# A change to a kernel

A Trainium2 kernel in raw Bass. Each change is traced through the code before it is run; then its result is given, and at the end why.

## The inputs

From the reference program:

~~~python
D_MODEL = 1024
BATCH = 1
SEQ = 512
DEPTH = 2
DEC_BATCH = 8
DEC_SEQ = 1
PAST_LEN = 4096
PAGE_SIZE = 128
N_BRANCH = 4
BR_WIDTH = D_MODEL // N_BRANCH
HEAD_DIM = 64
N_HEADS = BR_WIDTH // HEAD_DIM
RW_H = N_HEADS
RET_H = N_HEADS
GDN_H = N_HEADS
HG_H = N_HEADS
RW_LORA_W = D_MODEL // 16
RW_LORA_A = D_MODEL // 16
RW_LORA_G = D_MODEL // 8
RW_COLS = 3 * BR_WIDTH + RW_LORA_W + RW_LORA_A + RW_LORA_G
RW_GN_EPS = 64e-5
RET_COLS = 4 * BR_WIDTH
ROPE_BASE = 10000.0
GDN_CONV = 4
GDN_CONV_CH = 3 * BR_WIDTH
GDN_COLS = 4 * BR_WIDTH + 2 * GDN_H
HG_COLS = 4 * BR_WIDTH
GATE_COLS = N_BRANCH * D_MODEL
OFF_RET = RW_COLS
OFF_GDN = OFF_RET + RET_COLS
OFF_HG = OFF_GDN + GDN_COLS
OFF_GATE = OFF_HG + HG_COLS
IN_COLS = OFF_GATE + GATE_COLS
D_FF = ((8 * D_MODEL + 3 * 256 - 1) // (3 * 256)) * 256
CHUNK = 64
NORM_EPS = 1e-6
kernel_name = 'hybrid_rwkv7_retnet_gdn_hgrn2_step'
~~~

The reference program's inputs, by name, type and shape:

~~~text
x_prompt: float32 [1, 512, 1024]
x_sample: float32 [8, 1, 1024]
c_prompt: float32 [1, 1024]
c_sample: float32 [8, 1024]
state_rwkv: float32 [2, 8, 4, 64, 64]
state_rwkv_shift: float32 [2, 8, 1, 1024]
state_ret: float32 [2, 8, 4, 64, 64]
state_gdn: float32 [2, 8, 4, 64, 64]
state_gdn_conv: float32 [2, 8, 3, 768]
state_hgrn: float32 [2, 8, 4, 64, 64]
ada_w: float32 [2, 1024, 6144]
ada_b: float32 [2, 6144]
norm_mix_w: float32 [2, 1024]
w_in: float32 [2, 1024, 8200]
rw_mu: float32 [2, 1024]
rw_w0: float32 [2, 256]
rw_w2: float32 [2, 64, 256]
rw_a0: float32 [2, 256]
rw_a2: float32 [2, 64, 256]
rw_g2: float32 [2, 128, 256]
rw_k_k: float32 [2, 256]
rw_k_a: float32 [2, 256]
rw_r_k: float32 [2, 4, 64]
rw_ln_w: float32 [2, 256]
rw_ln_b: float32 [2, 256]
gdn_conv_w: float32 [2, 4, 768]
gdn_a_log: float32 [2, 4]
gdn_dt_bias: float32 [2, 4]
gdn_norm_w: float32 [2, 64]
hg_lb_logits: float32 [2, 256]
hg_norm_w: float32 [2, 256]
w_branch: float32 [2, 4, 256, 1024]
w_out: float32 [2, 1024, 1024]
norm_ffn_w: float32 [2, 1024]
w_gate_up: float32 [2, 1024, 5632]
w_down: float32 [2, 2816, 1024]
final_norm_w: float32 [1024]
~~~

## The kernel

This version passes the check below. Parts that the changes do not touch are left out, as marked.

~~~python
from contextlib import ExitStack
import numpy as np
import concourse.bass as bass
from concourse import mybir
F32 = mybir.dt.float32
F32R = mybir.dt.float32r
U8 = mybir.dt.uint8
ALU = mybir.AluOpType
ACT = mybir.ActivationFunctionType
AX_X = mybir.AxisListType.X
P128 = 128
D = 1024
KT = D // P128
SEQ, DEC = 512, 8
TT = SEQ + DEC
HALF = TT // 2
DEPTH = 2
HD = 64
CH = 128
NC = SEQ // CH
# ... lines 21 to 24 left out
LEVELS = 7
NSLOT = 8
HG, RW, GD, RT = range(4)
PLACE = {RW: 0, RT: 1, GD: 2, HG: 3}
# ... lines 29 to 44 left out
N_RET = 4 * CH + 2 * CH + 2 * CH
# ... lines 46 to 52 stand in the diff
    def gates(n):
        return [("gate", n, m) for m in range(KT)]
# ... lines 55 to 61 stand in the diff
        for i in range(stages):
# ... lines 63 to 66 left out
    tiles = [("ada", m) for m in range(N_ADA_FIRST)]
    for kind, n, m in plan_layer():
        if kind == "ada":
            tiles += [("ada", m + j) for j in range(ADA_STEP)]
# ... lines 71 to 76 left out
class Count:
    def __init__(self):
        self.n = {}
    def next(self, sem):
        self.n[sem.num] = self.n.get(sem.num, 0) + 1
        return self.n[sem.num]
def build(nc, xt, wall, wbranch, wsmall, params, lora, cond, consts, masks, rope, rettab, logits, fnorm, shift,
# ... lines 84 to 86 left out
    with ctx:
        def sb(name, shape, dt=F32):
            return ctx.enter_context(nc.sbuf_tensor(name, shape, dt))
# ... lines 90 to 101 left out
        PJ = placed("PJ", at_pj, [P128, 2, 8, TT])
# ... lines 103 to 119 left out
        MK = sb("MK", [P128, LEVELS + 1, P128], U8)
# ... lines 121 to 133 left out
        GC = sb("GC", [P128, 2, NC, 2])
        CD = sb("CD", [P128, 2, NC])
# ... lines 136 to 142 stand in the diff
        WK = arena[:, 0:at_tok].rearrange("p (w t i) -> p w t i", w=NSLOT, t=2)
        TK = arena[:, at_tok:at_scores].rearrange("p (w c t i) -> p w c t i", w=3, c=NC, t=2)
        SCF = arena[:, at_scores:at_scores + 4096]
        SC = SCF.rearrange("p (k u i) -> p k u i", k=4, u=8)
        GRF = arena[:, at_scores + 4096:at_scores + 6144]
        M = GRF[:, 0:1024].rearrange("p (u i) -> p u i", u=8)
        LT = GRF[:, 1024:2048].rearrange("p (u i) -> p u i", u=8)
        SD = GRF[:, 0:1024].rearrange("p (b v) -> p b v", v=HD)
        RHS, U, ST = GRF[:, 1024:1280], GRF[:, 1280:1536], GRF[:, 1536:1792].rearrange("p (t i) -> p t i", t=2)
# ... lines 152 to 154 left out
        RTB = WK[:, 7].rearrange("p t i -> p (t i)")[:, 0:N_RET]
        mx = ctx.enter_context(nc.psum_tensor("mx", [P128, 4, 512], F32))
        gm = ctx.enter_context(nc.psum_tensor("gm", [P128, 2, 2, 512], F32))
        quad = mx[:, :, 0:HALF]
        unit8 = mx[:, 0:2, :].rearrange("p e (x i) -> p (e x) i", x=4)
        unit8b = mx[:, 2:4, :].rearrange("p e (x i) -> p (e x) i", x=4)
# ... lines 161 to 163 left out
        RK, RB, AK, MT = (SC[:, k] for k in range(4))
        GAM = AK
        def cst(name):
            a, n = CONSTS[name]
            return CN[:, a:a + n]
# ... lines 169 to 174 stand in the diff
            return x.rearrange("p (h i) -> p h i", h=2)
        def chunked(x):
# ... lines 177 to 188 stand in the diff
        layer_sems = {}
# ... lines 190 to 200 left out
        mix_done_v, mix_done_a = s["mix_done_v"], s["mix_done_a"]
        operands_v, operands_a = s["operands_v"], s["operands_a"]
        for_scalar, for_vector = s["for_scalar"], s["for_vector"]
        vector_step, scalar_step = s["vector_step"], s["scalar_step"]
        small_loaded, state_free, state_loaded = s["small_loaded"], s["state_free"], s["state_loaded"]
# ... lines 206 to 213 left out
        init_loaded, init_step, init_act, final_sq, final_sum, final_rs, final_y, y_stored = (
            ctx.enter_context(nc.semaphore(n)) for n in
# ... lines 216 to 221 left out
        with nc.Block() as blk:
            @blk.sync
            def _(sp):
# ... lines 225 to 229 left out
            def _(dve):
                count = Count()
                def step(ins):
                    ins.then_inc(init_step, 1)
                    dve.wait_ge(init_step, count.next(init_step))
# ... lines 235 to 252 left out
            def _(act):
# ... lines 254 to 258 left out
        with nc.Fori(0, DEPTH) as layer:
# ... lines 260 to 292 left out
            splits = [(i, kind) for i, (kind, _) in enumerate(wall_tiles()) if kind != "ada"]
            late = next(j for j, (_, kind) in enumerate(splits) if kind == "out")
# ... lines 295 to 300 left out
            def _(sp):
# ... lines 302 to 336 left out
            def _(pool):
# ... lines 338 to 343 left out
                for j, (i, _) in enumerate(splits):
# ... lines 345 to 349 left out
                    else:
                        pool.wait_ge(hi_made, j + 1 - late)
                    pool.tensor_tensor(ring_lo[:, i % RING], ring[:, i % RING], hi.bitcast(F32), ALU.subtract
                                       ).then_inc(parts_ready, 1)
            @blk.tensor
# ... lines 355 to 363 stand in the diff
                    pe.wait_ge(ring_full[i % RING], 16 * (i // RING + 1))
# ... lines 365 to 371 left out
                def split_tile():
                    i = used[0]
                    used[0] += 1
                    pe.wait_ge(parts_ready, count.next(parts_ready))
# ... lines 376 to 408 left out
                def ada(m0, n):
# ... lines 410 to 427 left out
                def fill(most=FILL):
                    if current[0] is None and tasks and may_begin[0] and (tasks[0][0] != "gate" or tasks[0][1] in mixed):
                        begin()
                    if current[0] is not None:
                        for _ in range(most):
                            next(current[0], None)
# ... lines 434 to 465 left out
                def scores(j, cp, kk, qq):
                    for t in range(2):
                        for ci in range(2):
                            for e in range(2):
                                c = slice(CH * (2 * cp + ci), CH * (2 * cp + ci + 1))
                                r = slice(HD * e, HD * (e + 1))
                                x = CH * (2 * t + ci)
# ... lines 473 to 503 stand in the diff
                                                start=False, stop=True)
                        ins.then_inc(mix_done_v, 1)
                        operands()
                        for t, e, u, f in heads:
# ... lines 508 to 513 stand in the diff
                                continue
                            o = mx[HD * e:HD * (e + 1), 2, P128 * t:P128 * (t + 1)]
                            if n != GD:
                                pe.matmul(o, Vh[:, f:f + HD], RK[:, u, :], start=True, stop=False,
                                          skip_group_check=True)
# ... lines 519 to 533 stand in the diff
                        for k in range(2):
                            x = (TA, TB)[j][:, 8 * k:8 * k + 8, :].rearrange("p b v -> p (b v)")
                            ins = pe.matmul(mx[:, 2 * j + k, :], cst("blocks"), x, start=True, stop=True)
                    ins.then_inc(mix_done_v, 1)
# ... lines 538 to 542 left out
                    ins.then_inc(mix_done_v, 1)
                    yield
                def rms_out():
                    operands()
                    head_sums(WK[:, 1]).then_inc(mix_done_a, 1)
                    yield
                    yield
                def hgrn():
# ... lines 551 to 555 left out
                    to_tokens(1, WK[:, 3]).then_inc(mix_done_v, 1)
                    yield
                    for cp in range(2):
                        for lv in range(LEVELS + 1):
                            operands()
# ... lines 561 to 567 stand in the diff
                            yield
                    yield from samples(HG)
                    yield from rms_out()
                def rwkv():
                    for k, t in ((0, 6), (1, 6), (2, 7)):
                        pe.wait_ge(operands_a, count.next(operands_a))
                        over_pair(lambda tt: LO[:, k, P128 * tt:P128 * (tt + 1)],
                                  lambda tt: PJ[:, 1, t, :]).then_inc(mix_done_a, 1)
                    yield
                    operands()
                    head_sums(WK[:, 4]).then_inc(mix_done_a, 1)
                    yield
                    operands()
                    head_sums(WK[:, 4]).then_inc(mix_done_v, 1)
# ... lines 582 to 584 left out
                    to_tokens(1, pj(RW, 1)).then_inc(mix_done_v, 1)
                    operands()
                    to_tokens(0, WK[:, 1]).then_inc(mix_done_v, 1)
                    yield
                    for cp in range(2):
                        operands()
                        scores(0, cp, pj(RW, 1), WK[:, 6])
                        scores(1, cp, WK[:, 1], WK[:, 6]).then_inc(mix_done_v, 1)
                        yield
                        operands()
# ... lines 595 to 601 stand in the diff
                    yield from samples(RW)
                    operands()
                    head_sums(WK[:, 3]).then_inc(mix_done_v, 1)
                    yield
                    operands()
                    head_sums(WK[:, 0]).then_inc(mix_done_a, 1)
                    yield
                    yield
                def gdn():
                    yield
                    for _ in range(2):
                        operands()
                        head_sums(WK[:, 0]).then_inc(mix_done_a, 1)
                        yield
                    operands()
                    over_pair(lambda t: CN[0:4, CONSTS["sel"][0] + P128 * t:CONSTS["sel"][0] + P128 * (t + 1)],
                              lambda t: AB[0:4, :]).then_inc(mix_done_v, 1)
                    operands()
                    over_pair(lambda t: CN[32:36, CONSTS["sel"][0] + P128 * t:CONSTS["sel"][0] + P128 * (t + 1)],
                              lambda t: AB[32:36, :]).then_inc(mix_done_v, 1)
# ... lines 622 to 624 left out
                    to_tokens(1, WK[:, 4]).then_inc(mix_done_v, 1)
                    yield
                    operands()
                    to_tokens(0, WK[:, 3]).then_inc(mix_done_v, 1)
                    yield
                    for cp in range(2):
# ... lines 631 to 635 left out
                        ins.then_inc(mix_done_v, 1)
                        yield
                        operands()
# ... lines 639 to 645 stand in the diff
                    yield from samples(GD)
                    yield from rms_out()
                def retention():
                    for j in range(2):
                        operands()
                        over_pair(lambda t: cst("rot"), lambda t: pj(RT, j)[:, t, :]).then_inc(mix_done_v, 1)
# ... lines 652 to 654 left out
                    to_tokens(1, WK[:, 3]).then_inc(mix_done_v, 1)
                    yield
                    for cp in range(2):
                        operands()
                        scores(0, cp, pj(RT, 1), pj(RT, 0)).then_inc(mix_done_v, 1)
# ... lines 660 to 668 left out
                norm_sum()
# ... lines 670 to 679 stand in the diff
                        if m == STAGES[n] - 1:
# ... lines 681 to 708 left out
            def _(act):
                count = Count()
                g = [0]
                def step(ins, sem=scalar_step):
                    ins.then_inc(sem, 1)
                    act.wait_ge(sem, count.next(sem))
                def from_vector():
                    act.wait_ge(for_scalar, count.next(for_scalar))
                def products():
                    act.wait_ge(mix_done_a, count.next(mix_done_a))
# ... lines 719 to 735 left out
                def round_weights():
                    j = rounded[0]
                    rounded[0] += 1
                    if j < len(splits):
                        wait_for_tile(act, j)
                        act.activation(w_hi[:, j % 2], ring[:, splits[j][0] % RING], ACT.Copy).then_inc(hi_made, 1)
                def samples(n):
                    act.wait_ge(state_free, n + 1)
# ... lines 744 to 752 left out
                    if n == GD:
# ... lines 754 to 759 stand in the diff
                    step(act.activation(q4(WK[:, 1]), q4(WK[:, 1]), ACT.Exp, scale=-0.5))
                    dst = pj(n, 3) if n == HG else WK[:, 2]
# ... lines 762 to 764 left out
                def hgrn():
# ... lines 766 to 781 left out
                    step(act.activation(di(0), dec(WK[:, 1]), ACT.Exp))
                    step(act.activation(WK[:, 2, :, 0:SEQ], WK[:, 0, :, 0:SEQ], ACT.Exp))
# ... lines 784 to 798 stand in the diff
                    act.wait_ge(rows_ready, 1)
# ... lines 800 to 821 left out
                    p = slice(0, SEQ)
                    step(act.activation(WK[:, 5, :, p], WK[:, 6, :, p], ACT.Exp, scale=-1.0))
# ... lines 824 to 831 stand in the diff
                    rsqrt(q4(WK[:, 0]), quad, 1.0 / HD, "gn_eps")
                    yield
                    yield
                def gdn():
# ... lines 836 to 856 left out
                    step(act.activation(WK[:, 5, :, p], WK[:, 3, :, p], ACT.Exp))
# ... lines 858 to 874 stand in the diff
                step(act.activation(NA[:, :], par("a_log")[0:4], ACT.Exp), for_vector)
# ... lines 876 to 878 left out
                gates = 0
                mixers = {HG: hgrn(), RW: rwkv(), GD: gdn(), RT: retention()}
                for kind, n, m in plan:
# ... lines 882 to 885 left out
                    elif kind == "proj":
                        src, done = large_done()
                        act.activation(h2(PJ[:, n % 2, m, :]), src, ACT.Copy).then_inc(done, 1)
                    elif kind == "beta":
                        src, done = large_done()
                        act.activation(h2(AB[:, :]), src[0:64], ACT.Copy).then_inc(done, 1)
# ... lines 892 to 919 left out
                for f in range(FT):
                    src, _ = large_done()
# ... lines 922 to 935 left out
            def _(dve):
                count = Count()
                g = [0]
                tt, ts, stt = dve.tensor_tensor, dve.tensor_scalar, dve.scalar_tensor_tensor
                MUL, ADD, SUB = ALU.mult, ALU.add, ALU.subtract
                p = slice(0, SEQ)
# ... lines 942 to 947 stand in the diff
                    dve.wait_ge(mix_done_v, count.next(mix_done_v))
# ... lines 949 to 952 left out
                def taken(ins, sem):
                    ins.then_inc(sem, 1)
                    dve.wait_ge(sem, (g[0] + 1) // 2)
# ... lines 956 to 979 left out
                def cumulate(out, src):
# ... lines 981 to 1009 stand in the diff
                            step(ts(RHS, mx[:, 0, 0:256], -1.0, None, MUL), operands_v)
                        else:
                            step(tt(RHS, TK[:, 0, c].rearrange("p t i -> p (t i)"), mx[:, 0, 0:256], SUB), operands_v)
# ... lines 1013 to 1028 stand in the diff
                        step(tt(TA, SD, dib(4), MUL))
                    step(tt(TB, i64b, dib(3), MUL), operands_v)
# ... lines 1031 to 1047 left out
                def rms_out(n, out, weight):
# ... lines 1049 to 1056 left out
                        into_y(tt(Y[:, :, :], out, pj(n, 3), MUL), True)
                    else:
# ... lines 1059 to 1064 stand in the diff
                    from_scalar()
# ... lines 1066 to 1079 left out
                    cumulate(WK[:, 0], WK[:, 1])
# ... lines 1081 to 1113 stand in the diff
                def rwkv():
# ... lines 1115 to 1139 left out
                    step(tt(WK[:, 1], WK[:, 1], WK[:, 3], MUL))
# ... lines 1141 to 1147 stand in the diff
                    yield
# ... lines 1149 to 1164 left out
                    products()
# ... lines 1166 to 1184 stand in the diff
                    step(dve.memset(DI[:, 0, 0:1], 0.0), operands_v)
# ... lines 1186 to 1198 left out
                def gdn():
# ... lines 1200 to 1232 left out
                    products()
# ... lines 1234 to 1240 stand in the diff
                    from_scalar()
# ... lines 1242 to 1251 left out
                    cols = mx[:, 0:2, :].rearrange("p t (c e x) -> p t c e x", c=NC, e=2)[:, :, :, :, 0]
# ... lines 1253 to 1277 stand in the diff
                def retention():
# ... lines 1279 to 1291 left out
                    dmat = RTB[:, 0:4 * CH].rearrange("p (x i) -> p x i", x=4)
# ... lines 1293 to 1301 left out
                    take_tokens(0, 0)
# ... lines 1303 to 1317 stand in the diff
                def modulation(m0, n):
# ... lines 1319 to 1324 left out
                def residual(m, at):
                    src, done = large_done()
                    x = X[:, m, :]
# ... lines 1328 to 1339 stand in the diff
                from_scalar()
# ... lines 1341 to 1385 left out
        with nc.Block() as blk:
            @blk.vector
            def _(dve):
# ... lines 1389 to 1394 left out
            def _(pe):
# ... lines 1396 to 1402 left out
            def _(act):
# ... lines 1404 to 1409 left out
            def _(sp):
# ... lines 1411 to 1451 left out
    for lv in range(LEVELS):
# ... lines 1453 to 1468 left out
def kernel(**inputs):
# ... lines 1470 to 1483 left out
    ada, win = tiled(a["ada_w"]), a["w_in"]
    by_mixer = {n: tiled(win[:, :, off[n]:off[n] + 4 * R]) for n in off}
    gates = {n: tiled(win[:, :, off_gate + D * PLACE[n]:off_gate + D * (PLACE[n] + 1)]) for n in off}
# ... lines 1487 to 1548 left out
~~~

## The check

Each version is built for the chip and then run in the instruction-level simulator with its race detector on. The run must end, and the outputs must be finite and agree with the reference within bounds. A version can fail by a data race, a semaphore race, a deadlock, NaN or inf, wrong values, a read of memory that it has not written, or a refusal by the build. The simulator fills memory that was never written with NaN and refuses most reads of bytes that still belong to an earlier tile. The race detector takes semaphore waits and drains, with what follows from them, as order. Queue order serves between TensorE's matmuls and transposes, except in the row-tile case below; on another engine it does not order a compute instruction's write after an earlier compute instruction's read, whatever the distance. It also counts as data races, when nothing orders them, two engines on one PSUM bank and 32-partition quadrant, reads included; two matmuls from different row tiles of one tiling mode into one bank and quadrant; and two Pool instructions in which different Q7 cores both read or both write the same 16 partitions, the cores being counted from each operand's start partition. A wait on an engine's compute instruction covers its earlier compute instructions. Most reads of SBUF or PSUM bytes last written under another tensor's name are refused, padding included.

## Change 1, to the kernel above

~~~diff
--- before.py
+++ after.py
@@ -46,7 +46,7 @@
 N_ADA = 6 * KT
 N_ADA_FIRST = 2 * KT
 ADA_STEP = 4
-FILL = 20
+FILL, FILL_SHORT = 20, 8
 PARTS = (("lo", "hi"), ("hi", "lo"), ("hi", "hi"))
 STAGES = {HG: 28, RW: 31, GD: 32, RT: 13}
 def plan_layer():
@@ -55,7 +55,8 @@
     def project(n):
         return [("proj", n, m) for m in range(8)] + ([("beta", n, 0)] if n == GD else [])
     ada = [("ada", None, m) for m in range(N_ADA_FIRST, N_ADA, ADA_STEP)]
-    beside = {HG: project(RW) + ada, RW: gates(HG) + project(GD), GD: gates(RW) + project(RT), RT: gates(GD)}
+    assert len(ada) == 8
+    beside = {HG: [x for pair in zip(project(RW), ada) for x in pair], RW: gates(HG) + project(GD), GD: gates(RW) + project(RT), RT: gates(GD)}
     plan = project(HG)
     for n in (HG, RW, GD, RT):
         tasks, stages = beside[n], STAGES[n]
@@ -136,7 +137,7 @@
         EM = sb("EM", [P128, 2, NC])
         EC = sb("EC", [P128, 2, NC])
         S = sb("S", [P128, 2, P128])
-        SM = sb("SM", [P128, 2, P128])
+        SM, SN = sb("SM", [P128, 2, P128]), sb("SN", [P128, 2, P128])
         DI = sb("DI", [P128, 6, 16])
         at_tok = NSLOT * 2 * TT
         at_scores = at_tok + 3 * NC * 256
@@ -169,6 +170,8 @@
         def par(name, i=0, n=1):
             a = PARAMS[name][0]
             return PR[:, a + i:a + i + n]
+        def half_of(lv):
+            return slice(256 * (lv % 2), 256 * (lv % 2) + 256)
         def q4(x):
             return x.rearrange("p t (h i) -> p (t h) i", h=2)
         def h2(x):
@@ -177,12 +180,20 @@
             return x[:, :, 0:SEQ].rearrange("p t (c i) -> p t c i", c=NC)
         def units(x, n=8):
             return x.unsqueeze(1).to_broadcast([P128, n, P128])
+        def matrices(x):
+            return x.rearrange("p t i -> p (t i)")[:, 0:1024].rearrange("p (u i) -> p u i", u=8)
+        def halves(x, lv, late):
+            return x.rearrange("p u (n h i) -> p u n h i", h=2, i=1 << lv)[:, :, :, late, :]
+        def packed(x, lv):
+            return x.rearrange("p u (n i) -> p u n i", i=1 << lv)
         def dec(x):
             return x[:, :, SEQ:TT]
         def di(i):
             return DI[:, i, :].rearrange("p (t b) -> p t b", t=2)
         def dib(i):
             return DI[:, i, :].unsqueeze(2).to_broadcast([P128, 16, HD])
+        W = matrices(WK[:, 7])
+        L_LEVEL = {RW: (matrices(WK[:, 5]), matrices(PJ[:, 1, 6:8, :])), GD: (matrices(WK[:, 4]), matrices(WK[:, 2]))}
         i64b = cst("i64").unsqueeze(1).to_broadcast([P128, 16, HD])
         def pj(n, j):
             return PJ[:, n % 2, 2 * j:2 * j + 2, :]
@@ -355,9 +366,9 @@
             def _(pe):
                 count = Count()
                 used = [0, 0]
-                def operands():
-                    fill()
-                    pe.wait_ge(operands_v, count.next(operands_v))
+                def operands(most=FILL, sem=operands_v):
+                    fill(most)
+                    pe.wait_ge(sem, count.next(sem))
                 def ring_tile():
                     i = used[0]
                     used[0] += 1
@@ -473,31 +484,40 @@
                                 ins = pe.matmul(mx[:, 2 * j + e, x:x + CH], kk[r, t, c], qq[r, t, c],
                                                 start=True, stop=True)
                     return ins
-                def inverse(lmask, w):
-                    for _ in range(LEVELS):
-                        operands()
-                        for u in range(8):
-                            ins = pe.matmul(mx[:, u // 4, CH * (u % 4):CH * (u % 4 + 1)], lmask[:, u, :], M[:, u, :],
-                                            start=True, stop=True)
-                        ins.then_inc(mix_done_v, 1)
-                        operands()
-                        for u in range(8):
-                            pe.matmul(mx[:, u // 4, CH * (u % 4):CH * (u % 4 + 1)], w[:, u, :], MT[:, u, :],
-                                      start=True, stop=True)
-                        for u in range(8):
-                            ins = pe.matmul(mx[:, 2 + u // 4, CH * (u % 4):CH * (u % 4 + 1)], MT[:, u, :], w[:, u, :],
-                                            start=True, stop=True)
-                        ins.then_inc(mix_done_v, 1)
+                def inverse(n):
+                    operands()
+                    for u in range(8):
+                        ins = pe.transpose(mx[:, u // 4, CH * (u % 4):CH * (u % 4 + 1)], L_LEVEL[n][0][:, u, :], cst("ident"))
+                    ins.then_inc(mix_done_v, 1)
+                    yield
+                    for lv in range(1, LEVELS):
+                        l = L_LEVEL[n][lv % 2]
+                        for g in range(2):
+                            operands(FILL_SHORT)
+                            for u in range(4 * g, 4 * g + 4):
+                                ins = pe.matmul(mx[:, g, CH * (u % 4):CH * (u % 4 + 1)], l[:, u, :], M[:, u, :],
+                                                start=True, stop=True)
+                            ins.then_inc(mix_done_a, 1)
+                        for g in range(2):
+                            operands(FILL_SHORT, operands_a)
+                            for h, (a, b) in enumerate(((W, MT), (MT, W))[:1 if lv == LEVELS - 1 else 2]):
+                                for u in range(4 * g, 4 * g + 4):
+                                    x = 256 * h + 64 * (u % 4)
+                                    ins = pe.matmul(mx[:, 2 + g, x:x + 64].rearrange("p (n i) -> p n i", i=1 << lv),
+                                                    a[:, u, :], halves(b[:, u:u + 1, :], lv, 1 - h)[:, 0],
+                                                    start=True, stop=True)
+                            ins.then_inc(mix_done_v, 1)
                         yield
                 def chunk(n, c, qin, ain):
                     cs = slice(CH * c, CH * (c + 1))
                     heads = [(t, e, (e * 2 + t) * 2 + c % 2, HD * (2 * t + e)) for t in range(2) for e in range(2)]
                     V, K, B = TK[:, 0, c], TK[:, 1, c], TK[:, 2, c]
                     Vh = V.rearrange("p t i -> p (t i)")
+                    state = ((SM, SN) if n == RW else (S, SM))[c % 2]
                     operands()
                     if n in (RW, GD):
                         for t, e, u, f in heads:
-                            ins = pe.matmul(mx[:, 0, f:f + HD], ain[:, t, cs], SM[:, t, HD * e:HD * (e + 1)],
+                            ins = pe.matmul(mx[:, 0, f:f + HD], ain[:, t, cs], state[:, t, HD * e:HD * (e + 1)],
                                             start=True, stop=n == GD)
                             if n == RW:
                                 ins = pe.matmul(mx[:, 0, f:f + HD], AK[:, u, :], Vh[:, f:f + HD],
@@ -508,6 +528,14 @@
                             ins = pe.matmul(mx[:, 1, f:f + HD], MT[:, u, :], RHS[:, f:f + HD], start=True, stop=True)
                         ins.then_inc(mix_done_v, 1)
                         operands()
+                    if c % 2:
+                        pe.wait_ge(operands_a, count.next(operands_a))
+                    for t in range(2):
+                        o = mx[:, 3, P128 * t:P128 * (t + 1)]
+                        if n != GD:
+                            ins = pe.matmul(o, K[:, t, :], V[:, t, :], start=True, stop=n != RW)
+                        if n in (RW, GD):
+                            ins = pe.matmul(o, B[:, t, :], U[:, P128 * t:P128 * (t + 1)], start=n == GD, stop=True)
                     for t in range(2):
                         for tt, e, u, f in heads:
                             if tt != t:
@@ -519,15 +547,11 @@
                             if n in (RW, GD):
                                 pe.matmul(o, U[:, f:f + HD], RB[:, u, :], start=n == GD, stop=False,
                                           skip_group_check=True)
-                        pe.matmul(mx[:, 2, P128 * t:P128 * (t + 1)], SM[:, t, :], qin[:, t, cs], start=False, stop=True,
-                                  skip_group_check=True)
-                    for t in range(2):
-                        o = mx[:, 3, P128 * t:P128 * (t + 1)]
-                        if n != GD:
-                            ins = pe.matmul(o, K[:, t, :], V[:, t, :], start=True, stop=n != RW)
-                        if n in (RW, GD):
-                            ins = pe.matmul(o, B[:, t, :], U[:, P128 * t:P128 * (t + 1)], start=n == GD, stop=True)
-                    ins.then_inc(mix_done_v, 1)
+                        ins = pe.matmul(mx[:, 2, P128 * t:P128 * (t + 1)], state[:, t, :], qin[:, t, cs], start=False,
+                                        stop=True, skip_group_check=True)
+                    ins.then_inc(mix_done_a, 1)
+                    if c % 2:
+                        operands(FILL_SHORT, operands_a)
                 def samples(n):
                     operands()
                     for j in ([0, 1] if n in (RW, GD) else [1]):
@@ -561,7 +585,7 @@
                             if lv == 0:
                                 scores(lv % 2, cp, pj(HG, 1), pj(HG, 0)).then_inc(mix_done_v, 1)
                             else:
-                                scores(lv % 2, cp, WK[:, 6], WK[:, 5]).then_inc(mix_done_v, 1)
+                                scores(lv % 2, lv % 2, WK[:, 6], WK[:, 5]).then_inc(mix_done_v, 1)
                             yield
                         for ci in range(2):
                             chunk(HG, 2 * cp + ci, WK[:, 2], None)
@@ -595,7 +619,7 @@
                         scores(0, cp, pj(RW, 1), WK[:, 0])
                         scores(1, cp, WK[:, 1], WK[:, 0]).then_inc(mix_done_v, 1)
                         yield
-                        yield from inverse(lmask_of(RW), w_of)
+                        yield from inverse(RW)
                         for ci in range(2):
                             chunk(RW, 2 * cp + ci, WK[:, 6], WK[:, 0])
                             yield
@@ -639,7 +663,7 @@
                         scores(0, cp, pj(GD, 1), pj(GD, 0))
                         scores(1, cp, pj(GD, 1), WK[:, 1]).then_inc(mix_done_v, 1)
                         yield
-                        yield from inverse(lmask_of(GD), w_of)
+                        yield from inverse(GD)
                         for ci in range(2):
                             chunk(GD, 2 * cp + ci, WK[:, 6], WK[:, 5])
                             yield
@@ -670,10 +694,6 @@
                 finish()
                 may_begin[0] = True
                 mixers = {HG: hgrn(), RW: rwkv(), GD: gdn(), RT: retention()}
-                w_of = WK[:, 7].rearrange("p t i -> p (t i)")[:, 0:1024].rearrange("p (u i) -> p u i", u=8)
-                def lmask_of(n):
-                    slot = {RW: 5, GD: 4}[n]
-                    return WK[:, slot].rearrange("p t i -> p (t i)")[:, 0:1024].rearrange("p (u i) -> p u i", u=8)
                 for kind, n, m in plan[1:]:
                     if kind == "mix":
                         next(mixers[n])
@@ -754,6 +774,18 @@
                         act.dma_start(ROPE, rope).then_inc(rope_loaded, 16)
                         act.dma_start(RTB, rettab).then_inc(rope_loaded, 16)
                     yield
+                def take_chunk(c, out):
+                    products()
+                    step(act.activation(out[:, :, CH * c:CH * (c + 1)],
+                                        mx[:, 2, 0:256].rearrange("p (t i) -> p t i", t=2), ACT.Copy), operands_a)
+                def inverse():
+                    yield
+                    for _ in range(1, LEVELS):
+                        for g in range(2):
+                            products()
+                            step(act.activation(W[:, 4 * g:4 * g + 4, :], mx[:, g, :].rearrange("p (u i) -> p u i", u=4),
+                                                ACT.Copy), operands_a)
+                        yield
                 def rms_out(n):
                     products()
                     step(act.activation(q4(WK[:, 1]), quad, ACT.Ln, scale=1.0 / HD, bias=cst("eps")))
@@ -784,15 +816,15 @@
                     step(act.activation(WK[:, 3, :, 0:SEQ], WK[:, 3, :, 0:SEQ], ACT.Exp), for_vector)
                     yield
                     for cp in range(2):
-                        cs = slice(256 * cp, 256 * (cp + 1))
                         for lv in range(LEVELS + 1):
-                            if lv:
+                            if lv < LEVELS:
                                 from_vector()
-                                step(act.activation(WK[:, 4, :, cs], WK[:, 4, :, cs], ACT.Abs))
-                                step(act.activation(WK[:, 4, :, cs], WK[:, 4, :, cs], ACT.Exp, scale=-1.0), for_vector)
+                                x = WK[:, 4, :, half_of(lv + 1)]
+                                step(act.activation(x, x, ACT.Exp), for_vector)
                             yield
-                        yield
-                        yield
+                        for ci in range(2):
+                            take_chunk(2 * cp + ci, WK[:, 3])
+                            yield
                     yield from samples(HG)
                     yield from rms_out(HG)
                 def rwkv():
@@ -824,8 +856,13 @@
                     step(act.activation(WK[:, 6, :, p], WK[:, 6, :, p], ACT.Exp))
                     step(act.activation(WK[:, 0, :, p], WK[:, 0, :, p], ACT.Exp), for_vector)
                     yield
-                    for _ in range(2 * (2 + LEVELS + 2)):
-                        yield
+                    for cp in range(2):
+                        yield
+                        yield
+                        yield from inverse()
+                        for ci in range(2):
+                            take_chunk(2 * cp + ci, WK[:, 3])
+                            yield
                     yield from samples(RW)
                     yield
                     products()
@@ -858,17 +895,25 @@
                     step(act.activation(WK[:, 4, :, p], WK[:, 4, :, p], ACT.Exp), for_vector)
                     yield
                     yield
-                    for _ in range(2):
+                    for cp in range(2):
                         from_vector()
                         step(act.activation(GAM, GAM, ACT.Exp), for_vector)
                         yield
-                        for _ in range(1 + LEVELS + 2):
+                        yield
+                        yield from inverse()
+                        for ci in range(2):
+                            take_chunk(2 * cp + ci, WK[:, 0])
                             yield
                     yield from samples(GD)
                     yield from rms_out(GD)
                 def retention():
-                    for _ in range(3 + 2 * 3):
-                        yield
+                    for _ in range(3):
+                        yield
+                    for cp in range(2):
+                        yield
+                        for ci in range(2):
+                            take_chunk(2 * cp + ci, WK[:, 6])
+                            yield
                     yield from samples(RT)
                     yield from rms_out(RT)
                 act.wait_ge(small_loaded, 80)
@@ -942,6 +987,9 @@
                 def step(ins, sem=vector_step):
                     ins.then_inc(sem, 1)
                     dve.wait_ge(sem, count.next(sem))
+                def issue(ins, sem=vector_step):
+                    ins.then_inc(sem, 1)
+                    count.next(sem)
                 def from_scalar():
                     dve.wait_ge(for_vector, count.next(for_vector))
                 def products():
@@ -981,29 +1029,45 @@
                     for t in range(2):
                         for c in range(NC):
                             cs = slice(CH * c, CH * (c + 1))
-                            step(dve.tensor_tensor_scan(out[:, t, cs], cst("ones"), src[:, t, cs], 0.0, MUL, ADD))
+                            (step if (t, c) == (1, NC - 1) else issue)(dve.tensor_tensor_scan(out[:, t, cs], cst("ones"), src[:, t, cs], 0.0, MUL, ADD))
                 def to_end(out, src):
                     x = chunked(src)
                     return tt(chunked(out), x[:, :, :, CH - 1:CH].to_broadcast([P128, 2, NC, CH]), x, SUB)
                 def take_tokens(which, j, sem=vector_step):
                     step(dve.tensor_copy(TK[:, which].rearrange("p c t i -> p t c i"), tok4[j]), sem)
-                def inverse(lmask, w):
-                    step(dve.tensor_copy(M, units(cst("ident"))))
-                    step(dve.tensor_copy(MT, units(cst("ident"))))
-                    for lv in range(LEVELS):
-                        step(tt(lmask, LT, units(MK[:, lv, :]), MUL), operands_v)
-                        products()
-                        step(dve.tensor_copy(w, unit8), operands_v)
-                        products()
-                        step(tt(MT, MT, unit8, SUB))
-                        step(tt(M, M, unit8b, SUB))
-                        yield
-                def chunk(n, c, out):
+                def inverse(n):
+                    l = L_LEVEL[n]
+                    step(tt(l[0], LT, units(MK[:, 0, :]), MUL), operands_v)
+                    issue(tt(MT, units(cst("ident")), l[0], SUB))
+                    step(tt(l[1], LT, units(MK[:, 1, :]), MUL))
+                    products()
+                    for g in range(2):
+                        u = slice(4 * g, 4 * g + 4)
+                        step(tt(M[:, u, :], units(cst("ident"), 4), unit8[:, u, :], SUB), operands_v)
+                    yield
+                    for lv in range(1, LEVELS):
+                        if lv < LEVELS - 1:
+                            step(tt(l[(lv + 1) % 2], LT, units(MK[:, lv + 1, :]), MUL))
+                        for g in range(2):
+                            products()
+                            u = slice(4 * g, 4 * g + 4)
+                            x, y = (packed(mx[:, 2 + g, 256 * h:256 * (h + 1)].rearrange("p (u i) -> p u i", u=4), lv)
+                                    for h in range(2))
+                            m, mt = halves(M[:, u, :], lv, 0), halves(MT[:, u, :], lv, 1)
+                            if lv < LEVELS - 1:
+                                issue(tt(mt, mt, x, SUB))
+                                step(tt(m, m, y, SUB), operands_v)
+                            else:
+                                step(tt(mt, mt, x, SUB), operands_v if n == GD and g else vector_step)
+                        yield
+                def chunk(n, c):
                     if n == RW:
                         for t in range(2):
-                            step(ts(SM[:, t, :], S[:, t, :], EM[:, t, c:c + 1], None, MUL), (vector_step, operands_v)[t])
+                            step(ts((SM, SN)[c % 2][:, t, :], S[:, t, :], EM[:, t, c:c + 1], None, MUL),
+                                 (vector_step, operands_v)[t])
+                        now, then = S, S
                     else:
-                        step(dve.tensor_copy(SM[:, :, :], S[:, :, :]), operands_v)
+                        now, then = ((S, SM), (SM, S))[c % 2]
                     if n in (RW, GD):
                         products()
                         if n == RW:
@@ -1013,16 +1077,16 @@
                         products()
                         step(dve.tensor_copy(U, mx[:, 1, 0:256]), operands_v)
                     products()
-                    step(dve.tensor_copy(out[:, :, CH * c:CH * (c + 1)], mx[:, 2, 0:256].rearrange("p (t i) -> p t i", t=2)))
-                    for t in range(2):
-                        x = mx[:, 3, P128 * t:P128 * (t + 1)]
-                        last = c == NC - 1 and t == 1
-                        if n == RW:
-                            step(stt(ST[:, t, :], x, EC[:, t, c:c + 1], two_heads, MUL, MUL))
-                        else:
-                            step(tt(ST[:, t, :], x, two_heads, MUL))
-                        step(stt(S[:, t, :], S[:, t, :], CD[:, t, c:c + 1], ST[:, t, :], MUL, ADD),
-                             state_free if last else vector_step)
+                    x = mx[:, 3, 0:256].rearrange("p (t i) -> p t i", t=2)
+                    if n == RW:
+                        for t in range(2):
+                            (issue, step)[t](stt(ST[:, t, :], x[:, t, :], EC[:, t, c:c + 1], two_heads, MUL, MUL))
+                    else:
+                        step(tt(ST, x, two_heads.unsqueeze(1).to_broadcast([P128, 2, P128]), MUL))
+                    sem = operands_v if c == 1 or (c == 0 and n != RW) or (c == 2 and n != RW) else vector_step
+                    issue(stt(then[:, 0, :], now[:, 0, :], CD[:, 0, c:c + 1], ST[:, 0, :], MUL, ADD))
+                    step(stt(then[:, 1, :], now[:, 1, :], CD[:, 1, c:c + 1], ST[:, 1, :], MUL, ADD),
+                         state_free if c == NC - 1 else sem)
                 def samples(n, out):
                     dve.wait_ge(state_loaded, 16 * (n + 1))
                     if n in (RW, GD):
@@ -1059,6 +1123,20 @@
                         for t in range(2):
                             into_y(stt(Y[:, t, :], out[:, t, :], par(weight, t), pj(n, 3)[:, t, :], MUL, MUL), t == 1)
                     yield
+                def distances(cp, lv):
+                    b = 1 << (lv - 1)
+                    x = WK[:, 0, :, 256 * cp:256 * (cp + 1)].rearrange("p t (n i) -> p t n i", i=2 * b)
+                    o = WK[:, 4, :, half_of(lv)]
+                    step(tt(o.rearrange("p t (n i) -> p t n i", i=2 * b), x,
+                            x[:, :, :, b - 1:b].to_broadcast([P128, 2, 128 // b, 2 * b]), SUB))
+                    step(stt(o, o, -1.0, o, MUL, ALU.min), for_scalar)
+                def take_level(lv):
+                    products()
+                    x = unit8b if lv % 2 else unit8
+                    if lv == 0:
+                        step(tt(RK, x, units(cst("ident")), MUL))
+                    else:
+                        step(dve.copy_predicated(RK, units(MK[:, lv - 1, :]), x), operands_v if lv == LEVELS else vector_step)
                 def hgrn():
                     q, k, v = pj(HG, 0), pj(HG, 1), pj(HG, 2)
                     projected(HG)
@@ -1081,33 +1159,35 @@
                     step(to_end(WK[:, 3], WK[:, 0]), for_scalar)
                     yield
                     for i, x in ((1, q), (2, k), (3, v)):
-                        step(dve.tensor_copy(di(i), dec(x)))
+                        issue(dve.tensor_copy(di(i), dec(x)))
                     from_scalar()
                     step(dve.tensor_copy(CD[:, :, :], chunked(WK[:, 2])[:, :, :, CH - 1]))
                     step(tt(WK[:, 2, :, p], WK[:, 2, :, p], q[:, :, p], MUL))
                     step(tt(WK[:, 3, :, p], WK[:, 3, :, p], k[:, :, p], MUL), operands_v)
                     products()
                     take_tokens(0, 0)
-                    take_tokens(1, 1)
+                    distances(0, 1)
+                    take_tokens(1, 1, operands_v)
                     yield
                     for cp in range(2):
                         cs = slice(256 * cp, 256 * (cp + 1))
                         for lv in range(LEVELS + 1):
-                            if lv == 0:
-                                step(dve.memset(RK, 0.0), operands_v)
-                            else:
-                                b = 1 << (lv - 1)
-                                x, o = (WK[:, s, :, cs].rearrange("p t (n i) -> p t n i", i=2 * b) for s in (0, 4))
-                                step(tt(o, x, x[:, :, :, b - 1:b].to_broadcast([P128, 2, 128 // b, 2 * b]), SUB), for_scalar)
+                            if 0 < lv < LEVELS:
+                                distances(cp, lv + 1)
+                            if lv:
                                 from_scalar()
-                                step(tt(WK[:, 5, :, cs], q[:, :, cs], WK[:, 4, :, cs], MUL))
-                                step(tt(WK[:, 6, :, cs], k[:, :, cs], WK[:, 4, :, cs], MUL), operands_v)
-                            products()
-                            mask = MK[:, lv - 1 if lv else LEVELS, :]
-                            step(dve.copy_predicated(RK, units(mask), unit8b if lv % 2 else unit8))
+                                h = half_of(lv)
+                                issue(tt(WK[:, 5, :, h], q[:, :, cs], WK[:, 4, :, h], MUL))
+                                step(tt(WK[:, 6, :, h], k[:, :, cs], WK[:, 4, :, h], MUL), operands_v)
+                            if lv:
+                                take_level(lv - 1)
+                            if lv == LEVELS:
+                                take_level(lv)
+                            if lv == LEVELS and cp == 0:
+                                distances(1, 1)
                             yield
                         for ci in range(2):
-                            chunk(HG, 2 * cp + ci, WK[:, 3])
+                            chunk(HG, 2 * cp + ci)
                             yield
                     yield from samples(HG, WK[:, 3])
                     yield from rms_out(HG, WK[:, 3], "hg_norm")
@@ -1141,7 +1221,7 @@
                     for t in range(2):
                         step(stt(WK[:, 4, t, :], r[:, t, :], par("r_k", t), k[:, t, :], MUL, MUL), (vector_step, operands_v)[t])
                     for i, x in ((1, r), (2, k), (3, v), (5, WK[:, 1])):
-                        step(dve.tensor_copy(di(i), dec(x)))
+                        issue(dve.tensor_copy(di(i), dec(x)))
                     step(ts(di(4), dec(WK[:, 3]), -1.0, None, MUL))
                     products()
                     step(tt(q4(WK[:, 4]), q4(v), quad, MUL))
@@ -1166,19 +1246,17 @@
                     take_tokens(2, 0, operands_v)
                     yield
                     for cp in range(2):
-                        if cp:
-                            step(dve.memset(ST[:, 0, 0:1], 0.0), operands_v)
                         products()
-                        step(tt(RK, unit8, units(cst("incl")), MUL))
+                        issue(tt(RK, unit8, units(cst("incl")), MUL))
                         step(tt(RB, unit8b, units(cst("incl")), MUL), operands_v)
                         yield
                         products()
-                        step(tt(AK, unit8, units(cst("strict")), MUL))
+                        issue(tt(AK, unit8, units(cst("strict")), MUL))
                         step(dve.tensor_copy(LT, unit8b))
                         yield
-                        yield from inverse(lmask_of(RW), w_of)
+                        yield from inverse(RW)
                         for ci in range(2):
-                            chunk(RW, 2 * cp + ci, WK[:, 3])
+                            chunk(RW, 2 * cp + ci)
                             yield
                     out = WK[:, 3]
                     yield from samples(RW, out)
@@ -1234,7 +1312,7 @@
                     step(tt(q4(WK[:, 1]), quad, q4(k), MUL))
                     step(tt(q4(WK[:, 2]), quad, q4(v), MUL))
                     for i, x in ((1, q), (2, WK[:, 1]), (3, v), (5, k)):
-                        step(dve.tensor_copy(di(i), dec(x)))
+                        issue(dve.tensor_copy(di(i), dec(x)))
                     yield
                     cumulate(WK[:, 3], WK[:, 0])
                     step(to_end(WK[:, 4], WK[:, 3]), for_scalar)
@@ -1253,25 +1331,25 @@
                     step(dve.tensor_copy(GC[:, :, :, :], cols), operands_v)
                     yield
                     for cp in range(2):
-                        if cp:
-                            step(dve.memset(ST[:, 0, 0:1], 0.0), operands_v)
                         products()
                         for e in range(2):
                             for t in range(2):
                                 for ci in range(2):
                                     u = (e * 2 + t) * 2 + ci
-                                    step(ts(GAM[:, u, :], unit8[:, u, :], GC[:, t, 2 * cp + ci, e:e + 1], 0.0, SUB, ALU.min),
-                                         for_scalar if u == 7 else vector_step)
+                                    last = (e, t, ci) == (1, 1, 1)
+                                    (step if last else issue)(
+                                        ts(GAM[:, u, :], unit8[:, u, :], GC[:, t, 2 * cp + ci, e:e + 1], 0.0, SUB, ALU.min),
+                                        for_scalar if last else vector_step)
                         from_scalar()
                         step(tt(GAM, GAM, units(cst("incl")), MUL), operands_v)
                         yield
                         products()
-                        step(tt(RB, unit8, GAM, MUL))
+                        issue(tt(RB, unit8, GAM, MUL))
                         step(tt(LT, unit8b, GAM, MUL))
                         yield
-                        yield from inverse(lmask_of(GD), w_of)
+                        yield from inverse(GD)
                         for ci in range(2):
-                            chunk(GD, 2 * cp + ci, WK[:, 0])
+                            chunk(GD, 2 * cp + ci)
                             yield
                     yield from samples(GD, WK[:, 0])
                     yield from rms_out(GD, WK[:, 0], "gdn_norm")
@@ -1303,15 +1381,13 @@
                     take_tokens(1, 1, operands_v)
                     yield
                     for cp in range(2):
-                        if cp:
-                            step(dve.memset(ST[:, 0, 0:1], 0.0), operands_v)
                         products()
                         step(tt(RK.rearrange("p (x c) i -> p x c i", c=2),
                                 unit8.rearrange("p (x c) i -> p x c i", c=2),
-                                dmat.unsqueeze(2).to_broadcast([P128, 4, 2, CH]), MUL))
+                                dmat.unsqueeze(2).to_broadcast([P128, 4, 2, CH]), MUL), operands_v)
                         yield
                         for ci in range(2):
-                            chunk(RT, 2 * cp + ci, WK[:, 6])
+                            chunk(RT, 2 * cp + ci)
                             yield
                     yield from samples(RT, WK[:, 6])
                     yield from rms_out(RT, WK[:, 6], None)
@@ -1328,12 +1404,8 @@
                     step(ts(h2(WR), src, MOD[:, at + m, 0:1], None, MUL))
                     step(tt(WR[:, SEQ:TT], src[:, 1, HALF - DEC:HALF], MOD[:, at + m, 1:], MUL))
                     taken(tt(x, x, WR, ADD), done)
-                w_of = WK[:, 7].rearrange("p t i -> p (t i)")[:, 0:1024].rearrange("p (u i) -> p u i", u=8)
                 two_heads = cst("blocks")
                 WR = Y[:, 0, :]
-                def lmask_of(n):
-                    slot = {RW: 5, GD: 4}[n]
-                    return WK[:, slot].rearrange("p t i -> p (t i)")[:, 0:1024].rearrange("p (u i) -> p u i", u=8)
                 dve.wait_ge(small_loaded, 80)
                 step(dve.tensor_copy(lb[:, :], LB[:, bass.ds(layer, 1), :].rearrange("p l t -> p (l t)")))
                 step(ts(lbc[:, :], lb[:, :], -1.0, 1.0, MUL, ADD))
~~~

### Trace

1. The hunks, in the diff's order.
- `FILL_SHORT` is 8. `beside[HG]` interleaves `project(RW)` with `ada`, under an assert of 8.
- `SN` is added, [128, 2, 128] fp32, 1 KiB per partition.
- Helpers `half_of`, `matrices`, `halves`, `packed` and tables `W` (WK slot 7) and `L_LEVEL` (WK 5 and PJ 6:8; WK 4 and 2) are added.
- PE `operands` takes a fill amount and a semaphore.
- PE `inverse` starts with a transpose, then runs levels 1..6 in groups of four units on banks 0..3, with `mix_done_a`/`operands_a` between.
- PE `chunk`: the state operand alternates, the bank 3 products move in front of the bank 2 products, and the final increment changes from `mix_done_v` to `mix_done_a`; odd chunks wait on `operands_a`.
- PE hgrn scores use half `lv % 2`; rwkv and gdn call the new `inverse`.
- ACT: `take_chunk` evacuates bank 2, `inverse` evacuates banks 0/1; rwkv and gdn call both, hgrn and retention only `take_chunk`.
- DVE: `issue`, a new `inverse`, a `chunk` without `out`, `distances`, `take_level`, an earlier hgrn pipeline, and removed memsets in the three other mixers.

2. The plan. N_ADA is 48 and N_ADA_FIRST is 16, so `range(16, 48, 4)` has 8 entries; `project(RW)` also has 8. The assert holds and `zip` drops nothing. `wall_tiles` walks the same `plan_layer()`, so the weight order follows the task order. This closes.

3. HG levels, data. At lv, `half_of(lv)` gives columns 256*(lv%2) up to +256. DVE writes WK 5 and 6 there, and PE calls `scores(lv % 2, lv % 2, WK[:, 6], WK[:, 5])`, whose slice is `CH * (2 * cp + ci)`: with cp=1 that is columns 256..511. The halves agree. Output goes to banks 2*j+e, so odd levels land in `unit8b`, which `take_level` reads for odd lv. Is bank pair lv%2 free when level lv is written? Level lv's operands are released after `take_level(lv-2)`, in the previous iteration, has completed through `step`. Closed.

4. HG levels, the exponential. The old form was Abs and then Exp with scale -1. The new one is `stt(o, o, -1.0, o, MUL, ALU.min)`, min(-d, d) = -|d|, and then Exp. The values are the same. For cp=0, `distances` runs for level 1 before the loop and for levels 2..7 at lv=1..6, 7 increments of `for_scalar`. ACT does `if lv < LEVELS`, 7 waits and 7 `for_vector`. DVE runs `from_scalar()` at lv=1..7, 7 waits. For cp=1, level 1 comes from `distances(1, 1)` at lv=7 of cp=0, and the counts are again 7. Closed.

5. HG levels, `operands_v` and `mix_done_v`. PE waits 8 times in cp=0, at lv=0..7. DVE supplies `take_tokens(1, 1, operands_v)` and the WK 6 product at lv=1..7, 8 in all. PE increments `mix_done_v` 8 times. DVE takes levels 0..6 at lv=1..7 and level 7 at lv=7, 8 `products()`. `take_level(7)` also increments `operands_v`; that releases the first chunk. The semaphores are balanced on entering chunk 0.

6. `issue(tt(WK[:, 5] ...))` followed by a `step` on `operands_v`: can the first write be unfinished when PE reads it? The wait is on a later DVE instruction, and the check takes such a wait to cover the earlier ones. Closed.

7. HG chunk 0 on PE. n is HG, so the `if n in (RW, GD)` block with its two `mix_done_v` increments is skipped. The first `operands()` is met by `take_level(7)`. c % 2 is 0, so there is no `operands_a` wait. The lines then run: two bank 3 matmuls `ins = pe.matmul(o, K[:, t, :], V[:, t, :], ...)`, the bank 2 head products, and `ins = pe.matmul(mx[:, 2, ...], state[:, t, :], qin[:, t, cs], ...)`. The only increment after them is `ins.then_inc(mix_done_a, 1)`.

8. Does an increment of `mix_done_v` stand between the bank 3 and bank 2 products? The added block goes straight from the B/U matmul into `for t in range(2): for tt, e, u, f in heads:`. Old lines 514 to 518 between the two hunks are printed: `continue`, `o = mx[...]`, `if n != GD:`, a matmul and its continuation. None increments anything. The old final `ins.then_inc(mix_done_v, 1)` carries a minus. The hunk starts also agree: 508 to 528, then 519 to 547, a growth of exactly the 8 added lines. No such increment exists.

9. The consumers of chunk 0. ACT `take_chunk` calls `products()`, which waits on `mix_done_a`, copies bank 2 and increments `operands_a`. That side works. DVE `chunk` for HG sets `now, then = S, SM`, skips the RW/GD part and runs `products()` before `x = mx[:, 3, 0:256]`. Its DVE body is `dve.wait_ge(mix_done_v, count.next(mix_done_v))`. If N increments were consumed before the chunk, it needs N+1, and PE has made N.

10. Can PE reach another `mix_done_v` increment later? After chunk 0 PE may run filler tasks; `large_done` in ACT and DVE pairs these with separate `done` semaphores. The next mixer stage is HG chunk 1, which starts with `operands()`, a wait on `operands_v`. The value it wants comes from the end of DVE chunk 0, `step(stt(then[:, 1, :], ...), sem)`, where c=0 and n != RW select `operands_v`. That instruction stands behind the `products()` of step 9. DVE waits for PE and PE waits for DVE.

11. Could a surplus in the left-out HG prologue release it? The old chunk paired one `products()` with one increment for HG, and the old levels paired one with one. The new levels pair 8 with 8, and the prologue's PE lines are not altered, nor is a DVE `products()` removed there. No surplus arises from the diff.

12. The `operands_a` handshake: the odd chunk consumes the even chunk's increment before bank 2 is rewritten, and its own at its end, 2 and 2 per pair. Closed. In RW and GD chunks the U step consumes the second increment, and the following `products()` has the same missing partner; those stages are never reached.

13. `inverse`: PE makes 1 plus 2 per level increments of `mix_done_v`, and DVE has one `products()` for the transpose and two per level. ACT has two per level on `mix_done_a`. These balance. At the last level only `(W, MT)` runs, and DVE reads only x. No fault seen, and it lies behind the block.

14. Space: `SN` adds 1 KiB per partition; the total cannot be formed from the printed lines. A race before the first chunk was sought in steps 3 to 6 and not found.

15. Ranking. The lost `mix_done_v` increment for bank 3 is met in the first HG chunk of layer 0, on every schedule. DVE stops at `products()`, PE at chunk 1's `operands()`, and then ACT waits for products that never come. The forecast is a deadlock.

Verdict before the run: it deadlocks (chance of passing: 2 in 100).

### Result

The version deadlocked.

~~~text
DeadlockException: Deadlock detected!
simulate(): machine quiescent with 9 timeline(s) still parked — deadlock:
  Core 0: PE waits for DVE, DVE waits for PE.
  The program has branches, so an instruction said to be still to come may never run.
  Core 0: PE is stuck at I-2996 (EventSemaphore, just before kernel.py:536): operands_v (Sem109) is 19 and must be >= 20. DVE I-12073 (TensorTensor, kernel.py:1011) adds 1 on each pass of its loop, and DVE is stuck in that loop at I-12276; 154 more instructions would add to it.
  Core 0: DVE is stuck at I-12276 (TensorTensor, kernel.py:1085): mix_done_v (Sem107) is 9 and must be >= 10. PE I-2652 (Matmult, kernel.py:474) adds 1 on each pass of its loop, and PE is stuck in that loop at I-2996; 113 more instructions would add to it.
  Core 0: ACT is stuck at I-11103 (Activation, kernel.py:779): mix_done_a (Sem108) is 2 and must be >= 3. PE I-2119 (Matmult, kernel.py:460) adds 1 on each pass of its loop, and PE is stuck in that loop at I-2996; 75 more instructions would add to it.
  Core 0: SP is stuck at I-14066 (FusedRegOps, just before kernel.py:324): gemm_done (Sem102) is 17 and must be >= 18. PE I-2101 (Matmult, kernel.py:425) adds 1 on each pass of its loop, and PE is stuck in that loop at I-2996; 165 more instructions would add to it.
  Core 0: PL is stuck at I-1405 (EventSemaphore, j
~~~

## Trying a fix

Steps 7 to 10 found it: DVE at kernel.py:1085 has `mix_done_v` 9 of 10, and PE has `operands_v` 19 of 20. The bank 3 products need their own `mix_done_v` increment, placed before the bank 2 products; the shared `chunk` mends all four mixers.

~~~diff
--- before.py
+++ after.py
@@ -537,4 +537,5 @@
                         if n in (RW, GD):
                             ins = pe.matmul(o, B[:, t, :], U[:, P128 * t:P128 * (t + 1)], start=n == GD, stop=True)
+                    ins.then_inc(mix_done_v, 1)
                     for t in range(2):
                         for tt, e, u, f in heads:
~~~

Each chunk again gives DVE one `mix_done_v` for bank 3, beside `mix_done_a` for bank 2. The new risk is that DVE runs on while PE still reads the state: the alternating S, SM and SN cover that, and the later chunk's increment covers earlier matmuls. After the last chunk, safety likely rests on ACT starting the state load after `take_chunk`. Faults in `inverse` or in slot reuse, unreached so far, remain possible, but the printed counts balance. Chance of passing: 88 in 100.

The patched version passed the check.

The patched version passed in the simulator, race detector on; it was not run on a chip. The patch cures the fault: DVE gets its signal for bank 3, and ACT keeps `mix_done_a` for bank 2. It adds no needless order and gives up no part of the change. That safety after the last chunk rests on where ACT starts the state load was a guess at left-out lines; the pass shows only that no race was found.

## Why change 1 failed

The rule comes from the code: each `products()` needs one increment of its own engine's semaphore. Before the change, bank 3 was the last product of a chunk, and the closing `ins.then_inc(mix_done_v, 1)` released DVE for banks 2 and 3 together. A chip would hang too, because the Trainium skill's page on debugging hangs names unsatisfiable semaphore waits as a cause (not run).

The trace in hindsight. The trace's forecast of a deadlock was right, and steps 7 to 10 decided it. The stop places in the message confirm step 15. The separate large-tile semaphores of step 10 and the balance of the prologue in step 11 rested partly on left-out lines; the message shows that no surplus released DVE. The patched version carries the same `inverse` and level pipeline, which settles the doubts in steps 3 to 6 and 13 for the simulator, and the same `SN`, which settles step 14 for the build. The missing partner in RW and GD chunks, seen in step 12, is supplied by the same added line.

To carry over. When one closing increment is split or moved so that two engines each take a part of what it released, count the increments per semaphore against each consumer's waits for a whole chunk, and check that each engine's wait still has its own post.
